# A change to a kernel

A Trainium2 kernel in raw Bass. Each change is traced through the code before it is run; then its result is given, and at the end why.

## The inputs

From the reference program:

~~~python
D_MODEL = 1024
BATCH = 1
SEQ = 256
DEPTH = 1
DEC_BATCH = 8
DEC_SEQ = 8
PAST_LEN = 2048
PAGE_SIZE = 128
HEAD_DIM = 64
MIX_WIDTH = D_MODEL
CONV_CH = MIX_WIDTH // 4
CONV_K = 31
NSA_HEADS = MIX_WIDTH // 2 // HEAD_DIM
NSA_KV_HEADS = max(1, NSA_HEADS // 4)
GQA_GROUP = NSA_HEADS // NSA_KV_HEADS
CMP_BLOCK = 64
SEL_BLOCK = 64
N_SEL = 16
WINDOW = 512
Q_BLOCK = 64
FORCE_SCORE = 1e4
RET_HEADS = MIX_WIDTH // 4 // HEAD_DIM
RET_CHUNK = 128
N_EXPERTS = 32
TOP_K = 4
D_FF = D_MODEL
SWIGLU_LIMIT = 7.0
SWIGLU_ALPHA = 1.702
MOE_BLOCK = 128
PLE_DIM = 256
DEEPNORM_ALPHA = (2 * DEPTH) ** 0.25
DEEPNORM_BETA = (8 * DEPTH) ** -0.25
LN_EPS = 1e-5
NEG_INF = -1e30
TINY = 1e-30
COL_CONV = 2 * CONV_CH
COL_Q = NSA_HEADS * HEAD_DIM
COL_KV = 6 * NSA_KV_HEADS * HEAD_DIM
COL_GATE = 3 * NSA_HEADS
COL_RET = 4 * RET_HEADS * HEAD_DIM
IN_COLS = COL_CONV + COL_Q + COL_KV + COL_GATE + COL_RET
kernel_name = 'hybrid_conv_nsa_retention_moe_decoder_step'
~~~

The reference program's inputs, by name, type and shape:

~~~text
x_prompt: float32 [1, 256, 1024]
x_sample: float32 [8, 8, 1024]
p_prompt: float32 [1, 1, 256, 256]
p_sample: float32 [1, 8, 8, 256]
cache_nsa_kv: float32 [1, 160, 128, 4, 2, 64]
cache_win_kv: float32 [1, 8, 512, 2, 2, 64]
state_ret: float32 [1, 8, 4, 64, 64]
state_conv: float32 [1, 8, 30, 256]
page_table: int32 [8, 16]
w_in: float32 [1, 1024, 2840]
w_out: float32 [1, 1024, 1024]
conv_w: float32 [1, 31, 256]
conv_b: float32 [1, 256]
conv_ln_g: float32 [1, 256]
conv_ln_b: float32 [1, 256]
ret_norm_g: float32 [1, 256]
ln1_g: float32 [1, 1024]
ln1_b: float32 [1, 1024]
w_router: float32 [1, 1024, 32]
b_router: float32 [1, 32]
w_up: float32 [1, 32, 1024, 2048]
b_up: float32 [1, 32, 2048]
w_down: float32 [1, 32, 1024, 1024]
b_down: float32 [1, 32, 1024]
w_ple: float32 [1, 256, 1024]
w_plg: float32 [1, 1024, 1024]
ln2_g: float32 [1, 1024]
ln2_b: float32 [1, 1024]
~~~

## The kernel

This version passes the check below. Parts that the changes do not touch are left out, as marked.

~~~python
import math
F = 4
D, NPR, NB, TS = 1024, 256, 8, 8
NSM = NB * TS
NT = NPR + NSM
KT = D // 128
HD, HEADS, KV, GQ = 64, 8, 2, 4
PAST, PAGE = 2048, 128
NPG = PAST // PAGE
WIN = 512
RH, CC, CK = 4, 256, 31
NE, TOPK, FF, PLE = 32, 4, 1024, 256
CAP = 128
ROUNDS = -(-NT // CAP)
ENTRY = 16
HALF = CAP // 2
ALPHA = 2 ** 0.25
EPS, TINY, NEG = 1e-5, 1e-30, -1e30
LIMIT, SALPHA = 7.0, 1.702
MT = [128, 128, 64]
# ... lines 21 to 26 stand in the diff
                 tabcmp=32, pick=4 * 128, headmask=24)
    late = dict(distp=384, distcmp=2 * 4, dmask=RH * 128, dmask_s=RH * 64, qdec=2 * 128, qmask=2 * NB * 64)
    out, ends = {}, []
    for group in (sizes, late):
        at = 0
        for k, n in group.items():
            out[k] = (at, n)
            at += n
        ends.append(at)
# ... lines 36 to 39 left out
def constants():
    import numpy as np
    lay, n, n_late, late = const_layout()
    early, retention = np.zeros((128, n), np.float32), np.zeros((128, n_late), np.float32)
# ... lines 44 to 61 left out
    ds = q[None, :] - q[:, None]
# ... lines 63 to 89 left out
    d0, d1 = p[:, None] - k0, 128 + p[:, None] - k1
    put("distp", np.concatenate([np.where(d0 >= 0, d0, far), np.where(d1 >= 0, d1, far)], 1))
    ce = (np.arange(4) + 1) * 64 - 1
    dc = np.arange(256)[:, None] - ce[None, :]
    dc = np.where(dc >= 0, dc, far)
# ... lines 95 to 101 stand in the diff
    for p in range(4):
        out += [("pt", p, 0)] + ([("oT", p - 1)] if p else []) + [("pt", p, q) for q in range(1, 6)]
        if p < 3:
            out += [("sw", p + 1, c) for c in range(6)] + [("sc", p + 1)]
        out += [("o", p)]
# ... lines 107 to 128 left out
def build(nc, A, O):
# ... lines 130 to 134 left out
    MUL, ADD, SUB, MAXOP = ALU.mult, ALU.add, ALU.subtract, ALU.max
    JOB = jobs()
    LAY, NCONST, NLATE, LATE = const_layout()
    TE, VE, SE, GE = nc.tensor, nc.vector, nc.scalar, nc.gpsimd
    ctx = ExitStack()
    with ctx:
        def sem(name):
            return ctx.enter_context(nc.semaphore(name))
        def many(name, n):
            return [sem(f"{name}{k}") for k in range(n)]
        SLOT = 2048
        YCOLS = 2 * D + 3 * 128
        SIZE = 52960 - 8 * SLOT - YCOLS
        early_part = ctx.enter_context(nc.sbuf_tensor("early", [128, 8 * SLOT], f32))
        y_part = ctx.enter_context(nc.sbuf_tensor("y_part", [128, YCOLS], f32))
        arena = ctx.enter_context(nc.sbuf_tensor("arena", [128, SIZE], f32))
        page_ids = ctx.enter_context(nc.sbuf_tensor("page_ids", [1, NB * NPG], i32))
# ... lines 152 to 156 left out
        conv_w = ctx.enter_context(nc.sbuf_tensor("conv_w", [128, 2, CK + 1], f32))
        psum = ctx.enter_context(nc.psum_tensor("psum", [128, 8, 512], f32))
        def split(a, dims):
            if len(dims) == 1:
                return a
            names = "abcd"[:len(dims)]
            return a.rearrange(f"p ({' '.join(names)}) -> p {' '.join(names)}",
                               **{x: d for x, d in zip(names, dims)})
        class Cut:
            def __init__(self, at, end, of=None):
                self.at, self.end, self.of = at, end, arena if of is None else of
            def take(self, *dims):
                a = self.of[:, self.at:self.at + math.prod(dims)]
                self.at += math.prod(dims)
                assert self.at <= self.end, (dims, self.at, self.end)
                return split(a, dims)
        U0 = 4 * SLOT
        C0 = U0 + NTILE * NT
# ... lines 175 to 178 left out
        slots01, slots23 = Cut(0, U0).take(2, NPG, 2, 128), ec0.take(2, NPG, 2, 128)
        cmp_slot = ec0.take(2, NPG, 2, 128)
        sel_slot = [slots01[:, 0], slots01[:, 1], slots23[:, 0], slots23[:, 1], cmp_slot[:, 0], cmp_slot[:, 1],
                    slots01[:, 0], slots01[:, 1]]
        w_out = Cut(0, U0).take(KT, D)
        w_plg = Cut(0, 4 * SLOT, early_part).take(KT, D)
        w_ple = Cut(4 * SLOT, 5 * SLOT, early_part).take(2, D)
        late_sb = early_part[:, 5 * SLOT:5 * SLOT + NLATE]
        assert NLATE <= 2 * SLOT
        retc = Cut(7 * SLOT, 8 * SLOT, early_part)
        s_in, q_wide = retc.take(2, NB, 64), retc.take(2, NB, 64)
        uT = Cut(U0, C0).take(NTILE, NT)
        early_sb = arena[:, C0:C0 + NCONST]
        def const(name, *dims):
            o, n = LAY[name]
            return split((late_sb if name in LATE else early_sb)[:, o:o + n], dims or (n,))
        ident, ones = const("ident"), const("ones")
# ... lines 196 to 201 stand in the diff
        hT = mixT
        xc = Cut(X0, SIZE)
        w_in = Cut(X0 + 3 * 1024, SIZE).take(4, KT, 128)
        win = xc.take(4, 2, 512)
        PT = xc.take(22, 128)
        assert xc.at <= X0 + 3072 + 4096
        xc.at = X0 + 3072 + 4096
        convP, convS, convY = xc.take(2, CK - 1 + NPR), xc.take(2, NB, CK - 1 + TS), xc.take(2, NT)
        vecs = xc.take(3, CC)
        cm, vcr = xc.take(NB, 2, 32), xc.take(2, 128)
        pc2 = Cut(X0, X0 + 3072 + 4096)
# ... lines 213 to 215 left out
        v_wide = Cut(X0, X0 + 2048).take(RH, NB, 64)
        sm = xc
        cmp_p = sm.take(2, 4)
        pcm, pgc, score, score2, score3 = sm.take(32), sm.take(32), sm.take(40), sm.take(40), sm.take(40)
        selb, st = sm.take(32), sm.take(32)
        gsig, gs, gtmp = sm.take(3, 24), sm.take(4, 3), split(PT[:, 0, 0:96], (4, 24))
# ... lines 222 to 225 left out
        stats, mv, rstd = er.take(4, 6), er.take(4, 2), er.take(4)
        su = Cut(U0 + 11 * NT, C0)
        S, Qbd, Vnew, o_rows = su.take(2688), su.take(NB, 64), su.take(2, 128), su.take(128)
        fac_pair = er.take(4, 2)
        ru = Cut(U0 + 11 * NT, C0)
# ... lines 231 to 238 stand in the diff
        ec = Cut(X0, SIZE)
        wr, br, hu, pT, xg = ec.take(KT, NE), ec.take(2, NE), ec.take(2 * FF), ec.take(2, NT), ec.take(D)
        gg, uu = ec.take(8, CAP), ec.take(8, CAP)
        bup = ec.take(NE, 16)
        NI = ROUNDS * NE
# ... lines 244 to 253 left out
        hidden = split(hu, (2, FF))
# ... lines 255 to 282 left out
        const_in, late_in, x_in, ids_in = sem("const_in"), sem("late_in"), sem("x_in"), sem("ids_in")
        w_in_here, cmp_here, sel_here = many("w_in_here", 4), many("cmp_here", 2), many("sel_here", NB)
        odd_here = many("odd_here", 2)
        batch_means = sem("batch_means")
        conv_in, vec_in, wout_in, plg_in, ple_in = sem("conv_in"), sem("vec_in"), sem("wout_in"), sem("plg_in"), sem("ple_in")
        sin_in, xrow_in, ln1_in, ln2_in, moe_in = sem("sin_in"), sem("xrow_in"), sem("ln1_in"), sem("ln2_in"), sem("moe_in")
        vnew_in = sem("vnew_in")
        conv_e, conv_ready = sem("conv_e"), sem("conv_ready")
        gsig_ready, qbd_ready = sem("gsig_ready"), sem("qbd_ready")
        means_ready, cmp_max, cmp_exp, pcm_ready = sem("means_ready"), sem("cmp_max"), sem("cmp_exp"), sem("pcm_ready")
        pgc_ready = sem("pgc_ready")
        s_max, s_exp = sem("s_max"), sem("s_exp")
        pmean_ready, pc_max, pc_exp, pc_ready = sem("pmean_ready"), sem("pc_max"), sem("pc_exp"), sem("pc_ready")
        p_max, p_exp, p_fac, p_scaled = sem("p_max"), sem("p_exp"), sem("p_fac"), sem("p_scaled")
        kd_ready, qd_ready, rets_ready = sem("kd_ready"), sem("qd_ready"), sem("rets_ready")
        ret_e, ret_done, convn_in, conv_sig, mix_ready = sem("ret_e"), sem("ret_done"), sem("convn_in"), sem("conv_sig"), sem("mix_ready")
        states_ready = sem("states_ready")
        h_ready, top_ready, top_exp, sig_e = sem("h_ready"), sem("top_ready"), sem("top_exp"), sem("sig_e")
        mask_ready, G_ready, items_ready, rank_ready = sem("mask_ready"), sem("G_ready"), sem("items_ready"), sem("rank_ready")
        w_here, up_used, down_used = many("w_here", 12), sem("up_used"), sem("down_used")
        h_stored, slots_clear, entries_in, flat_ready = sem("h_stored"), sem("slots_clear"), sem("entries_in"), sem("flat_ready")
        slots_full, xg_clear, xg_here = sem("slots_full"), sem("xg_clear"), sem("xg_here")
        x_turned, x_ready = sem("x_turned"), sem("x_ready")
        hu_ready, hu_turned, turned_read, g_ready, e_ready, act_ready = sem("hu_ready"), sem("hu_turned"), sem("turned_read"), sem("g_ready"), sem("e_ready"), sem("act_ready")
        gates_ready = sem("gates_ready")
        listed_ready = sem("listed_ready")
        slots_here, low_ready, out_full, out_read = sem("slots_here"), sem("low_ready"), sem("out_full"), sem("out_read")
        wo_shifted = sem("wo_shifted")
        sum_ready, square_ready, var2_ready, std2_ready, y_mean = sem("sum_ready"), sem("square_ready"), sem("var2_ready"), sem("std2_ready"), sem("y_mean")
# ... lines 312 to 318 stand in the diff
            return psum[:, bank(job), :]
        def full(eng, job):
            eng.wait_ge(bank_full[bank(job)], JOB[job] // 8 + 1)
        def freed(eng, job):
            eng.wait_ge(bank_free[bank(job)], JOB[job] // 8 + 1)
# ... lines 324 to 326 left out
        def steps(eng, s, start=0):
            n = [0]
            def seen(ins):
                n[0] += 1
                ins.then_inc(s, 1)
# ... lines 332 to 338 stand in the diff
            regs = [eng.alloc_register(f"page{n}") for n in range(4)]
            def page_loads(b, dst, part, here):
                with eng.Fori(0, NPG // 4) as k:
                    eng.load(regs, page_ids[0:1, bass.ds(k * 4 + b * NPG, 4)])
                    pages = [eng.snap(reg, min_val=0, max_val=A["pages"].shape[0] - 1) for reg in regs]
                    for n, page in enumerate(pages):
                        eng.dma_start(dst[:, bass.ds(k * 1024 + n * 256, 256)],
                                      A["pages"][bass.ds(page, 1), :, part * 256:part * 256 + 256].rearrange("a p n -> (a p) n"))\
                            .then_inc(here, 16)
            return page_loads
        def four_pages(eng):
            regs = [eng.alloc_register(f"four{n}") for n in range(4)]
            def load(b, k, here):
                at, dst = b * NPG + k * 4, sel_slot[b].rearrange("p a b c -> p (a b c)")
                eng.load(regs, page_ids[0:1, at:at + 4])
                for n, reg in enumerate(regs):
                    page = eng.snap(reg, min_val=0, max_val=A["pages"].shape[0] - 1)
                    eng.dma_start(dst[:, k * 1024 + n * 256:k * 1024 + n * 256 + 256],
                                  A["pages"][bass.ds(page, 1), :, 256:512].rearrange("a p n -> (a p) n")).then_inc(here, 16)
# ... lines 358 to 382 stand in the diff
            sel_load(page_loads, 6)
            full(sp, ("o", 1))
# ... lines 385 to 390 stand in the diff
            sp.dma_start(w_ple, A["w_ple"]).then_inc(ple_in, 16)
            full(sp, ("o", 3))
            sp.dma_start(w_out, A["w_out"]).then_inc(wout_in, 16)
            full(sp, ("po", 1, 3))
            sp.dma_start(pT, A["pT"]).then_inc(ple_in, 16)
            freed(sp, ("rS_s", 1))
            sp.dma_start(acc[:, 0:2], A["x_rows"][0:256].rearrange("(m p) d -> p m d", p=128)).then_inc(xrow_in, 16)
            sp.dma_start(acc[0:64, 2], A["x_rows"][256:320]).then_inc(xrow_in, 16)
            up = A["w_up"].rearrange("e (k p) n -> e k p n", p=128)
            down = A["w_down"].rearrange("e (k a p) n -> e k p a n", p=128, a=2)
            def load_up(e, k):
                src = up[e, k] if isinstance(e, int) else up[bass.ds(e, 1), k].rearrange("e p n -> (e p) n")
                sp.dma_start(chunk_in[k], src).then_inc(w_here[k], 16)
            def load_down(e, c):
                dst = chunk_in[8 + c].rearrange("p (a n) -> p a n", a=2)
                src = down[e, c] if isinstance(e, int) else down[bass.ds(e, 1), c].rearrange("e p a n -> (e p) a n")
                sp.dma_start(dst, src).then_inc(w_here[8 + c], 16)
            sp.wait_ge(rows_out, 16 * 13)
            sp.wait_ge(conv_out, 48)
            full(sp, ("mx", 2))
            sp.dma_start(ln, A["ln"][:, 0:2]).then_inc(ln1_in, 16)
            sp.dma_start(wr, A["w_router"]).then_inc(moe_in, 16)
            sp.dma_start(br, A["b_router"]).then_inc(moe_in, 16)
            sp.dma_start(bup, A["b_up"]).then_inc(moe_in, 16)
            for n in range(3):
                sp.dma_start(bdn[n * NE:(n + 1) * NE, :], A["b_down"]).then_inc(moe_in, 16)
            sp.dma_start(entries, A["entries"]).then_inc(entries_in, 16)
# ... lines 418 to 431 left out
            sp.dma_start(ln2, A["ln"][:, 2:4]).then_inc(ln2_in, 16)
# ... lines 433 to 460 left out
        def _(pe):
            def mm(out, lhsT, rhs, start, stop):
                return TE.matmul(out, lhsT, rhs, start=start, stop=stop, skip_group_check=True)
            def turn(out, in_):
                return TE.transpose(out, in_, ident[0:in_.shape[0], 0:in_.shape[0]])
            def close(ins, job):
                ins.then_inc(bank_full[bank(job)], 1)
# ... lines 468 to 479 stand in the diff
                freed(pe, ("proj", j))
            for m in range(3):
                for what, tiles in (("rowsA", (TCK, TCV, TSK, TSV)), ("rowsB", (TWK, TWV, TGATE)),
                                    ("rowsC", (TRV, TRV + 1, TRG, TRG + 1)), ("rowsD", (TRK, TRK + 1))):
                    job = (what, m)
                    open_bank(pe, job)
                    for n, t in enumerate(tiles):
                        K = 24 if t == TGATE else 128
                        last = turn(ps(job)[0:MT[m], n * 128:n * 128 + K], uT[0:K, t, tok(m)])
# ... lines 489 to 491 left out
            for p in range(4):
                last = mm(ps(("gates",))[:, 24 * p:24 * p + 24], const("pick", 4, 128)[0:64, p], gsig[0:64, 2], True, True)
# ... lines 494 to 496 left out
            def sample_cmp(p):
                job = ("sc", p)
                open_bank(pe, job)
                pe.wait_ge(batch_means, 2 * p + 2)
# ... lines 501 to 514 left out
            def sample_scores(p):
                for c in range(6):
                    job = ("sw", p, c)
                    open_bank(pe, job)
                    for b2 in range(2):
                        b = 2 * p + b2
                        pe.wait_ge(sel_here[b], 16 if b in (5, 7) else 16 * (NPG + 1))
                        if b in (5, 7):
                            pe.wait_ge(odd_here[b // 2 - 2], 16 * NPG)
# ... lines 524 to 536 left out
            def part_of_output(p, values, begin, end):
                for n in range(begin, end):
                    v, rows, t = values[n]
# ... lines 540 to 663 left out
            for c in range(3):
# ... lines 665 to 682 left out
                for hp in range(2):
                    for z in range(2):
                        hh = 2 * hp + z
                        last = mm(ps(("ro", c, z))[0:M, hh * 64:hh * 64 + 64], attT[0:M, hh, 0:M], rvR[0:M, c, hh * 64:hh * 64 + 64], True, c != 1)
                        if hp and c != 1:
                            close(last, ("ro", c, z))
                    if c == 1:
                        for z in range(2):
                            hh = 2 * hp + z
                            last = mm(ps(("ro", c, z))[0:M, hh * 64:hh * 64 + 64], q_dec[head(hh), hh // 2], S1[head(hh), hh // 2], False, True)
                            if hp:
                                close(last, ("ro", c, z))
                if c < 2:
                    job = ("rS", c)
                    open_bank(pe, job)
                    pe.wait_ge(kd_ready, c + 1)
                    for hh in range(RH):
                        last = mm(ps(job)[head(hh), (hh // 2) * 64:(hh // 2) * 64 + 64], kd[:, hh * 64:hh * 64 + 64],
# ... lines 701 to 707 stand in the diff
                    last = turn(ps(job)[0:MT[c], k * 128:k * 128 + 128], convY[:, k, tok(c)])
                close(last, job)
            for z in range(2):
                open_bank(pe, ("ri", z))
            for hp in range(2):
                for b in range(NB):
                    for z in range(2):
                        job, hh = ("ri", z), 2 * hp + z
                        last = mm(ps(job)[0:64, hh * 64:hh * 64 + 64], q_wide[head(hh), hh // 2, b],
                                  s_in[head(hh), hh // 2, b], b == 0, b == NB - 1)
                        if hp and b == NB - 1:
                            close(last, job)
            for hp in range(2):
                job = ("rS_s", hp)
                open_bank(pe, job)
                for hh in (2 * hp, 2 * hp + 1):
                    last = mm(ps(job)[head(hh), :], kd[0:64, hh * 64:hh * 64 + 64], v_wide[0:64, hh], True, True)
# ... lines 725 to 733 left out
            for m in range(3):
# ... lines 735 to 737 left out
                for k in range(4):
                    src = (convR if k < 2 else retR)[0:MT[m], m, (k % 2) * 128:(k % 2) * 128 + 128]
# ... lines 740 to 823 left out
            for m in range(3):
                for c in range(2):
                    job, at = ("bd", m, c), NE * ((2 * m + c) % 3)
# ... lines 827 to 887 left out
            def item(i, begin, end):
                here = is_many(i)
# ... lines 890 to 929 left out
            def last_rows(r):
# ... lines 931 to 933 left out
                here = is_many(i)
# ... lines 935 to 965 left out
            n_items = pe.value_load(items_i[0:1, 0:1], min_val=NE, max_val=NI)
# ... lines 967 to 972 left out
        def _(act):
            seen = steps(act, act_step)
            def root(n, v):
                act.wait_ge(var_ready, n + 1)
                SE.activation(v, v, ACT.Sqrt).then_inc(std_ready, 1)
            def take(job, *pairs):
                full(act, job)
# ... lines 980 to 1003 stand in the diff
                take(("rowsB", m), (kvR[0:M, m, 4:6], b[0:M, 0:256].rearrange("p (a b) -> p a b", a=2)),
                     (gateR[0:M, m], b[0:M, 256:280]))
                freed(act, ("rowsB", m))
                SE.activation(gsig[0:M, m], gateR[0:M, m], ACT.Sigmoid).then_inc(gsig_ready, 1)
                take(("rowsD", m), (rkR[0:M, m], ps(("rowsD", m))[0:M, 0:256]))
            freed(act, ("rowsA", 2))
            full(act, ("rowsD", 2))
            act.wait_ge(conv_ready, 1)
            act.dma_start(Vnew[0:64, 0], kvR[0:64, 2, 5]).then_inc(vnew_in, 16)
            act.dma_start(Vnew[64:128, 1], kvR[0:64, 2, 3]).then_inc(vnew_in, 16)
            def exp_s(p, n):
                a, b = ((0, 576), (576, 2688))[n]
                act.wait_ge(s_max, 2 * p + n + 1)
                SE.activation(S[:, a:b], S[:, a:b], ACT.Exp, bias=nmx[:, n + 1:n + 2],
                              accum_out=sums[:, n + 1:n + 2]).then_inc(s_exp, 1)
            pages_of = four_pages(act)
            for p in range(4):
                exp_s(p, 0)
                act.wait_ge(cmp_max, p + 1)
                SE.activation(st, st, ACT.Exp, bias=nmx[:, 0:1], accum_out=sums[:, 0:1]).then_inc(cmp_exp, 1)
                if p in (1, 2):
                    pages_of(2 * p + 3, 2, odd_here[p - 1])
                exp_s(p, 1)
                if p in (1, 2):
                    pages_of(2 * p + 3, 3, odd_here[p - 1])
                if p:
                    full(act, ("o", p - 1))
                take(("vc", p), (vcr[0:32], ps(("vc", p))[0:32, 0:256].rearrange("p (a b) -> p a b", a=2)))
                for q in (0, 2, 4):
                    take(("pt", p, q), (PT[:, 4 * q:4 * q + 4], ps(("pt", p, q)).rearrange("p (a b) -> p a b", a=4)))
                if p == 0:
                    act.wait_ge(batch_means, NB)
                if p < 2:
                    for k in range(2):
                        pages_of(2 * p + 5, k, odd_here[p])
            full(act, ("o", 3))
            take(("pcv",), (vcp[0:4], ps(("pcv",))[0:4, 0:128]))
            act.wait_ge(pc_max, 1)
            SE.activation(pcs, pcs, ACT.Exp).then_inc(pc_exp, 1)
            def soften(m):
                Kq = 128 * (m // 8 + 1)
                for b2 in range(2):
                    act.wait_ge(p_max, 2 * m + b2 + 1)
                    SE.activation(Sp[:, m % 4, b2, 0:Kq], Sp[:, m % 4, b2, 0:Kq], ACT.Exp, bias=nmxp[:, m % 4, b2:b2 + 1],
                                  accum_out=sump[:, m % 4, b2:b2 + 1]).then_inc(p_exp, 1)
            def scale_p(m):
                act.wait_ge(p_fac, m + 1)
                Kq = 128 * (m // 8 + 1)
                for b2 in range(2):
                    last = SE.activation(Sp[:, m % 4, b2, 0:Kq], Sp[:, m % 4, b2, 0:Kq], ACT.Copy, scale=facp[:, m % 4, b2:b2 + 1])
# ... lines 1054 to 1068 left out
            SE.activation(sig[:, 0:2], rgR[:, 0:2], ACT.Sigmoid).then_inc(ret_e, 1)
            SE.activation(sig[0:64, 2], rgR[0:64, 2], ACT.Sigmoid).then_inc(ret_e, 1)
# ... lines 1071 to 1074 left out
            for m in range(3):
# ... lines 1076 to 1078 left out
                SE.activation(sig[0:M, m], convR[0:M, m], ACT.Sigmoid).then_inc(conv_sig, 1)
            act.wait_ge(rows_out, 16 * 13)
# ... lines 1081 to 1094 left out
            SE.activation(sg[0:64, 0:512], ps(("wo", 2, 0))[64:128], ACT.Copy).then_inc(wo_shifted, 1)
# ... lines 1096 to 1100 left out
            for m in range(3):
                M = MT[m]
                act.wait_ge(top_ready, m + 1)
                SE.activation(g4[0:M, m], top8[0:M, m, 0:4], ACT.Exp, bias=neg_top[0:M, m:m + 1], accum_out=gsum[0:M, m:m + 1]).then_inc(top_exp, 1)
            def squash_gate(m):
                M = MT[m]
                for c in range(2):
# ... lines 1108 to 1111 left out
                    SE.activation(sg[0:M, 0:512], ps(job)[0:M], ACT.Sigmoid).then_inc(bank_free[bank(job)], 1)
            def rows_copy(i):
                act.wait_ge(x_turned, i + 1)
                SE.activation(x_sb.rearrange("p (a k) n -> p a (k n)", a=2), psum[:, 6:8, :], ACT.Copy).then_inc(x_ready, 1)
            def last_squash():
# ... lines 1117 to 1120 left out
                SE.activation(sg[0:64, 512:D], ps(job)[64:128], ACT.Sigmoid).then_inc(bank_free[bank(job)], 1)
            squash_gate(0)
            squash_gate(1)
            act.wait_ge(rows_out, 16 * 13)
# ... lines 1125 to 1128 left out
            def hidden_copy(i, many_slots):
                with act.If(many_slots > 0):
                    act.wait_ge(up_used, i * 8 + 8)
                    SE.activation(hidden.rearrange("p g (b n) -> p (g b) n", b=2), psum[:, 0:4, :], ACT.Copy).then_inc(hu_ready, 1)
                with act.If(many_slots < 1):
                    act.wait_ge(up_used, i * 8 + 8)
                    SE.activation(hidden[:, 0].rearrange("p (b n) -> p b n", b=2), psum[:, 0:2, :], ACT.Copy).then_inc(hu_ready, 1)
# ... lines 1136 to 1145 left out
            def squash(i, many_slots):
                with act.If(many_slots > 0):
                    act.wait_ge(g_ready, i + 1)
                    SE.activation(act_sb, gg, ACT.Sigmoid, scale=SALPHA).then_inc(e_ready, 1)
                with act.If(many_slots < 1):
                    act.wait_ge(g_ready, i + 1)
                    SE.activation(act_sb[:, :, 0:HALF], gg[:, :, 0:HALF], ACT.Sigmoid, scale=SALPHA).then_inc(e_ready, 1)
            def item(i, end):
                here = is_many(i)
# ... lines 1155 to 1174 left out
            def statistics():
                for m in range(3):
# ... lines 1177 to 1179 left out
                    SE.activation(spare, acc[0:M, m], ACT.Copy, scale=-1.0 / D, accum_out=mean).then_inc(y_mean, 1)
                    act.wait_ge(y_mean, m + 1)
                    SE.activation(spare, acc[0:M, m], ACT.Square, bias=mean, accum_out=y_sq[0:M, m:m + 1]).then_inc(square_ready, 1)
                    act.wait_ge(var2_ready, m + 1)
                    SE.activation(y_std[0:M, m:m + 1], y_sq[0:M, m:m + 1], ACT.Sqrt).then_inc(std2_ready, 1)
# ... lines 1185 to 1195 left out
        def _(dve):
            seen = steps(dve, dve_step)
            def take(job, *pairs):
                full(dve, job)
                for dst, src in pairs:
                    last = VE.tensor_copy(dst, src)
                last.then_inc(bank_free[bank(job)], 1)
                freed(dve, job)
# ... lines 1204 to 1209 left out
            def normed(seen, src, dst, n, width, mvt, stt, rs):
                for k in range(n):
                    w = width // n
                    seen(VE.bn_stats(stt[:, k], src[:, k * w:(k + 1) * w]))
                seen(VE.bn_aggr(mvt, stt[:, 0:n]))
                inverse_root(seen, rs, mvt[:, 1:2])
                seen(VE.tensor_scalar(dst, src, mvt[:, 0:1], rs, SUB, MUL))
            for k in range(2):
                VE.memset(convP[:, k, 0:CK - 1], 0.0)
            seen(VE.memset(score, -1.0))
            def cache_means(b):
                dve.wait_ge(cmp_here[b % 2], 16 * NPG * (b // 2 + 1))
                for kind in range(2):
                    last = VE.tensor_reduce(cm[:, b, kind].rearrange("p (a b) -> p a b", b=2),
# ... lines 1224 to 1242 stand in the diff
                take(("rowsA", m), (kvR[0:M, m, 0:4], a[0:M].rearrange("p (a b) -> p a b", a=4)))
                take(("rowsC", m), (rvR[0:M, m], c[0:M, 0:256]), (rgR[0:M, m], c[0:M, 256:512]))
            for kind, t in enumerate((TCK, TCV)):
                seen(VE.tensor_reduce(cmp_p[:, kind], uT[:, t, 0:NPR].rearrange("p (n s) -> p n s", s=64), AX, ADD))
            VE.tensor_scalar(cmp_p, cmp_p, 1.0 / 64, None, MUL).then_inc(pmean_ready, 1)
# ... lines 1248 to 1251 left out
            for g in range(2):
                gp = slice(g * 64, g * 64 + 64)
                last = VE.tensor_copy(Qbd[gp, :, g * 32:g * 32 + 32].rearrange("p b (i t) -> p b i t", t=TS),
                                      uT[gp, TQ:TQ + 4, NPR:NT].rearrange("p i (b t) -> p b i t", t=TS))
# ... lines 1256 to 1265 left out
            def add_bias(p):
                if p:
                    full(dve, ("pt", p - 1, 5))
                for c in range(6):
# ... lines 1270 to 1275 left out
                    else:
                        at = 640 + 512 * (c - 2)
# ... lines 1278 to 1299 left out
            def select(p):
                job = ("imp", p)
                full(dve, job)
                VE.tensor_copy(score[:, 1:31], ps(job)[:, 1:31]).then_inc(bank_free[bank(job)], 1)
# ... lines 1304 to 1326 left out
            def take_output(p):
                src = ps(("oT", p))[:, 0:128].rearrange("p (b g i t) -> p b g i t", b=2, g=2, i=4)
                cols = slice(NPR + 16 * p, NPR + 16 * p + 16)
                full(dve, ("oT", p))
                for g in range(2):
                    gp = slice(g * 64, g * 64 + 64)
                    last = VE.tensor_copy(mixT[gp, 2:6, cols].rearrange("p i (b t) -> p i b t", b=2),
                                          src[gp, :, g].rearrange("p b i t -> p i b t"))
                last.then_inc(bank_free[bank(("oT", p))], 1)
# ... lines 1336 to 1345 stand in the diff
                    take(("pt", p, q), (PT[:, 4 * q:4 * q + 4], ps(("pt", p, q)).rearrange("p (a b) -> p a b", a=4)))
                b = ps(("pt", p, 5))
                take(("pt", p, 5), (PT[:, 20], b[:, 0:128]), (PT[0:32, 21], b[0:32, 128:256]))
                factor(p, 1)
# ... lines 1350 to 1433 left out
            def conv_norm(m):
# ... lines 1435 to 1438 left out
                VE.tensor_tensor(convR[0:M, m], convR[0:M, m], vecs[0:M, 1], ADD).then_inc(convn_in, 1)
            dve.wait_ge(vec_in, 16)
            for c in range(2):
# ... lines 1442 to 1445 left out
                if c:
                    full(dve, ("ro", 0, 1))
                    VE.tensor_tensor(q_dec, uT[:, TRQ:TRQ + 2, 128:256], const("qdec", 2, 128), MUL).then_inc(qd_ready, 1)
# ... lines 1449 to 1564 left out
            def place(m):
# ... lines 1566 to 1570 left out
                at = rank[0:M, m]
# ... lines 1572 to 1669 left out
            dve.wait_ge(rows_out, 16 * 13)
# ... lines 1671 to 1683 left out
            def hidden_rows(i, e, many_slots):
# ... lines 1685 to 1692 left out
                def rows(n):
# ... lines 1694 to 1696 left out
                    VE.tensor_scalar(u, u, LIMIT, -LIMIT, ALU.min, MAXOP).then_inc(dve_loop, 4)
                    dve.wait_ge(g_ready, i + 1)
                    dve.wait_ge(dve_loop, i * LINKS + 4)
                    VE.scalar_tensor_tensor(out=u, in0=u, scalar=1.0, in1=g, op0=ADD, op1=MUL).then_inc(dve_loop, 6)
                    dve.wait_ge(dve_loop, i * LINKS + LINKS)
# ... lines 1702 to 1788 left out
            n_items = dve.value_load(items_i[0:1, 0:1], min_val=NE, max_val=NI)
# ... lines 1790 to 1792 left out
            with dve.If(n_items > NE):
# ... lines 1794 to 1796 left out
                    add_round(1)
                    stream(2)
                    finish(2)
                with dve.If(n_items < 2 * NE + 1):
# ... lines 1801 to 1841 stand in the diff
            freed(pool, ("rS_s", 1))
            pool.dma_start(O["ret_s"], s_in).then_inc(states_out, 16)
            pool.wait_ge(entries_in, 16)
            pool.wait_ge(slots_clear, 16)
            pool.wait_ge(xg_clear, 1)
            for m in range(3):
                pool.wait_ge(flat_ready, m + 1)
                for k in range(TOPK):
                    pool.indirect_dma_start(out=slot_dram, out_offset=bass.IndirectOffsetOnAxis(ap=flat_i[0:MT[m], m, k:k + 1], axis=0),
# ... lines 1851 to 1855 left out
            def gather(i):
                pool.indirect_dma_start(out=xg, out_offset=None, in_=h_dram,
                                        in_offset=bass.IndirectOffsetOnAxis(ap=listed[:, i:i + 1] if i else slots[:, 0, 0:1].bitcast(u32), axis=0),
                                        bounds_check=NT - 1, oob_is_err=False).then_inc(xg_here, 16)
# ... lines 1860 to 1875 left out
            for m in range(3):
                pool.wait_ge(y_out, m + 1)
                pool.dma_start(O["y"][m * 128:m * 128 + MT[m]], acc[0:MT[m], m]).then_inc(y_stored, 16)
            pool.wait_ge(conv_out, 48)
            pool.wait_ge(wincopy_out, 16)
            pool.wait_ge(rows_out, 16 * 13)
# ... lines 1882 to 1884 left out
def lay_out(x):
# ... lines 1886 to 1888 left out
    rows = np.concatenate([a["x_prompt"].reshape(NPR, D), a["x_sample"].reshape(NSM, D)])
    pr = np.concatenate([a["p_prompt"].reshape(NPR, PLE), a["p_sample"].reshape(NSM, PLE)])
    w = a["w_in"][0]
    at = {}
    o = 0
    for name, n in (("a", 256), ("g", 256), ("q", 512), ("kv", 768), ("gate", 24), ("rq", 256), ("rk", 256), ("rv", 256), ("rg", 256)):
        at[name] = w[:, o:o + n]
# ... lines 1896 to 1902 left out
    w_in = cols.reshape(KT, 128, NTILE, 128).transpose(2, 1, 0, 3)
    cache = a["cache_nsa_kv"][0].reshape(-1, PAGE, 4, 128)
    pages = np.stack([cache[:, :, 0].transpose(0, 2, 1), cache[:, :, 1].transpose(0, 2, 1),
# ... lines 1906 to 1916 left out
    early, late = constants()
# ... lines 1918 to 1921 left out
    out = dict(
        xT=ktiles(c(rows.T)), pT=ktiles(c(pr.T)), x_rows=rows, w_in=w_in, pages=pages.reshape(len(cache), 128, 512),
# ... lines 1924 to 1928 left out
        state_conv=a["state_conv"][0].transpose(2, 0, 1).reshape(2, 128, NB, CK - 1).transpose(1, 0, 2, 3),
        conv_w=cw.T.reshape(2, 128, CK + 1).transpose(1, 0, 2),
        state_ret=a["state_ret"][0].reshape(NB, 2, 2, 64, 64).transpose(2, 3, 1, 0, 4).reshape(128, 2, NB, 64),
        vecs=spread(np.stack([a["conv_ln_g"][0], a["conv_ln_b"][0], a["ret_norm_g"][0]])),
        ln=spread(np.stack([a["ln1_g"][0], a["ln1_b"][0], a["ln2_g"][0], a["ln2_b"][0]])),
        early=early, late=late,
        empty=np.full((CAP * ROUNDS * NE, ENTRY), 1 << 24, np.int32), entries=entries)
    return {k: c(v) for k, v in out.items()}
OUTPUTS = dict(y=(NT, D), nsa_p=(NPR, 4, 128), nsa_s=(NSM, 4, 128), win_p=(NPR, 2, 128), win_s=(NB, WIN, 256),
               ret_p=(128, 2, 64), ret_s=(128, 2, NB, 64), conv_p=(128, 2, CK - 1), conv_s=(128, 2, NB, CK - 1))
def kernel(**inputs):
# ... lines 1940 to 1945 left out
    A = {k: nc.dram_tensor(f"in_{k}", v.shape, mybir.dt.from_np(v.dtype), kind="ExternalInput").ap() for k, v in arrays.items()}
    O = {k: nc.dram_tensor(f"out_{k}", s, mybir.dt.float32, kind="ExternalOutput").ap() for k, s in OUTPUTS.items()}
    build(nc, A, O)
    run = run_bass_kernel_spmd(nc, [{f"in_{k}": v for k, v in arrays.items()}], core_ids=[0])
# ... lines 1950 to 1958 left out
~~~

## The check

Each version is built for the chip and then run in the instruction-level simulator with its race detector on. The run must end, and the outputs must be finite and agree with the reference within bounds. A version can fail by a data race, a semaphore race, a deadlock, NaN or inf, wrong values, a read of memory that it has not written, or a refusal by the build. The simulator fills memory that was never written with NaN and refuses most reads of bytes that still belong to an earlier tile.

## Change 1, to the kernel above

~~~diff
--- before.py
+++ after.py
@@ -21,6 +21,7 @@
 SPACED = [4 + 5 * k for k in range(6)]
 TQ, TCK, TSK, TWK, TRQ, TRK, TA, TG, TCV, TSV, TWV, TGATE, TRV, TRG = 0, 4, 5, 6, 7, 9, 11, 13, 15, 16, 17, 18, 19, 21
 NTILE = 23
+ORDER = [TG, TG + 1, TA, TA + 1] + [t for t in range(NTILE) if not TA <= t < TG + 2]
 def const_layout():
     sizes = dict(ident=128, lower=128, ones=128, headsum=128, iota=128, kdec=RH, kdec_s=RH,
                  cdec=2, cdec_s=2, bmask=NB, tabwin=WIN, tabsel=WIN, chunkbase=4, tabnew=4 * 128,
@@ -95,7 +96,7 @@
     put("distcmp", np.stack([dc[:128], dc[128:]], 1))
     return early, retention
 def jobs():
-    out = [("proj", j) for j in range(NTILE)]
+    out = [("proj", j) for j in ORDER]
     out += [(w, m) for m in range(3) for w in ("rowsA", "rowsB", "rowsC", "rowsD")]
     out += [("gates",)]
     out += [("sw", 0, c) for c in range(6)] + [("sc", 0), ("imp", 0), ("vc", 0)]
@@ -196,6 +197,7 @@
         rc = Cut(R0, M0)
         er = Cut(0, YCOLS, y_part)
         kvR, gateR = er.take(3, 6, 128), er.take(3, 24)
+        conv_state = split(y_part[:, 0:2 * NB * (CK - 1)], (2, NB, CK - 1))
         rvR, rgR, rkR = rc.take(3, 256), rc.take(3, 256), rc.take(3, 256)
         xT = Cut(M0, X0).take(KT, NT)
         mixT = Cut(M0, X0).take(KT, NT)
@@ -231,8 +233,7 @@
         attT, q_dec, kd = ru.take(RH, 128), ru.take(2, 128), ru.take(256)
         S1, S2 = ru.take(2, 64), ru.take(2, 64)
         retR, convR, sig = ru.take(3, 256), ru.take(3, 256), ru.take(3, 256)
-        conv_t = Cut(C0 - NPR, C0).take(NPR)
-        assert ru.at <= C0 - NPR and su.at <= C0 - NPR
+        assert ru.at <= C0 and su.at <= C0
         acc = Cut(U0, C0).take(3, D)
         h = Cut(U0 + 3 * D, C0).take(3, D)
         ln = Cut(R0, M0).take(2, D)
@@ -312,7 +313,7 @@
         y_stored, var_ready, std_ready = sem("y_stored"), sem("var_ready"), sem("std_ready")
         y_ready, y_out = sem("y_ready"), sem("y_out")
         rows_out, states_out, wincopy_out, conv_out = sem("rows_out"), sem("states_out"), sem("wincopy_out"), sem("conv_out")
-        dve_step, act_step, pool_step, dve_loop, dve_tail = sem("dve_step"), sem("act_step"), sem("pool_step"), sem("dve_loop"), sem("dve_tail")
+        dve_step, act_step, conv_step, dve_loop, dve_tail = sem("dve_step"), sem("act_step"), sem("conv_step"), sem("dve_loop"), sem("dve_tail")
         def bank(job):
             return JOB[job] % 8
         def ps(job):
@@ -332,7 +333,7 @@
                 eng.wait_ge(s, start + n[0])
             seen.count = n
             return seen
-        CONV_STEPS = 2 * 2 * (1 + 2 * (CK - 1))
+        CONV_STEPS = 2 * 2 * CK
         NSLOPE = [-(2.0 ** -(hh + 1)) for hh in range(HEADS)]
         block = ctx.enter_context(nc.Block())
         def page_loader(eng):
@@ -358,25 +359,35 @@
             return load
         def sel_load(page_loads, b):
             page_loads(b, sel_slot[b].rearrange("p a b c -> p (a b c)"), 1, sel_here[b])
+        def cmp_load(eng, page_loads, b):
+            if b >= 2:
+                eng.wait_ge(batch_means, b - 1)
+            page_loads(b, cmp_slot[:, b % 2].rearrange("p a b c -> p (a b c)"), 0, cmp_here[b % 2])
         def window_load(eng, b):
             eng.dma_start(win[:, b % 4], A["windows"][b]).then_inc(sel_here[b], 16)
         @block.sync
         def _(sp):
             sp.dma_start(page_ids[:, :], A["page_table"]).then_inc(ids_in, 16)
             page_loads = page_loader(sp)
-            def cmp_load(b):
-                if b >= 2:
-                    sp.wait_ge(batch_means, b - 1)
-                page_loads(b, cmp_slot[:, b % 2].rearrange("p a b c -> p (a b c)"), 0, cmp_here[b % 2])
             sp.wait_ge(ids_in, 16)
             sp.wait_ge(x_in, 16)
-            sp.wait_ge(w_in_here[0], 16)
+            sp.dma_start(conv_state, A["state_conv"]).then_inc(conv_in, 16)
+            sp.dma_start(conv_w[:, :, :], A["conv_w"]).then_inc(conv_in, 16)
+            cmp_load(sp, page_loads, 0)
+            for b in range(3):
+                window_load(sp, b)
+            cmp_load(sp, page_loads, 2)
             sp.dma_start(early_sb, A["early"]).then_inc(const_in, 16)
+            cmp_load(sp, page_loads, 4)
+            cmp_load(sp, page_loads, 6)
+            sp.dma_start(vecs, A["vecs"]).then_inc(vec_in, 16)
+            full(sp, ("proj", ORDER[-1]))
+            window_load(sp, 3)
+            sp.wait_ge(batch_means, NB - 1)
+            sel_load(page_loads, 4)
+            sp.wait_ge(batch_means, NB)
+            sel_load(page_loads, 5)
             sp.dma_start(slot_dram, A["empty"]).then_inc(slots_clear, 16)
-            for b in range(NB):
-                cmp_load(b)
-            sp.wait_ge(batch_means, NB)
-            sel_load(page_loads, 4)
             full(sp, ("o", 0))
             window_load(sp, 4)
             window_load(sp, 5)
@@ -385,6 +396,16 @@
             window_load(sp, 6)
             window_load(sp, 7)
             sp.dma_start(w_plg, A["w_plg"]).then_inc(plg_in, 16)
+            for m in range(3):
+                for w in ("rowsA", "rowsB"):
+                    freed(sp, (w, m))
+            for m in range(2):
+                sp.dma_start(O["nsa_p"][m * 128:m * 128 + 128], kvR[:, m, 0:4]).then_inc(rows_out, 16)
+                sp.dma_start(O["win_p"][m * 128:m * 128 + 128], kvR[:, m, 4:6]).then_inc(rows_out, 16)
+            sp.dma_start(O["nsa_s"], kvR[0:64, 2, 0:4]).then_inc(rows_out, 16)
+            for b in range(NB):
+                rows = kvR[b * TS:(b + 1) * TS, 2, 4:6].rearrange("p a b -> p (a b)")
+                sp.dma_start(O["win_s"][b, WIN - TS:WIN], rows).then_inc(rows_out, 16)
             full(sp, ("o", 2))
             sp.dma_start(late_sb, A["late"]).then_inc(late_in, 16)
             sp.dma_start(s_in, A["state_ret"]).then_inc(sin_in, 16)
@@ -468,12 +489,12 @@
             def tok(m):
                 return slice(m * 128, m * 128 + MT[m])
             pe.wait_ge(x_in, 16)
-            for j in range(NTILE):
+            for n, j in enumerate(ORDER):
                 job = ("proj", j)
                 open_bank(pe, job)
-                pe.wait_ge(w_in_here[j % 4], 16 * (j // 4 + 1))
+                pe.wait_ge(w_in_here[n % 4], 16 * (n // 4 + 1))
                 for k in range(KT):
-                    last = mm(ps(job)[:, 0:NT], w_in[:, j % 4, k], xT[:, k], k == 0, k == KT - 1)
+                    last = mm(ps(job)[:, 0:NT], w_in[:, n % 4, k], xT[:, k], k == 0, k == KT - 1)
                 close(last, job)
             pe.wait_ge(const_in, 16)
             for j in range(NTILE):
@@ -701,7 +722,7 @@
                                   rvR[:, c, hh * 64:hh * 64 + 64], True, True)
                     close(last, job)
                 if c == 0:
-                    pe.wait_ge(pool_step, CONV_STEPS)
+                    pe.wait_ge(conv_step, CONV_STEPS)
                 job = ("cv", c)
                 open_bank(pe, job)
                 for k in range(2):
@@ -980,24 +1001,35 @@
                 for dst, src in pairs:
                     last = SE.activation(dst, src, ACT.Copy)
                 last.then_inc(bank_free[bank(job)], 1)
-            def tile_load(j):
-                act.dma_start(w_in[:, j % 4], A["w_in"][j]).then_inc(w_in_here[j % 4], 16)
+            def tile_load(n):
+                act.dma_start(w_in[:, n % 4], A["w_in"][ORDER[n]]).then_inc(w_in_here[n % 4], 16)
+            page_regs = [act.alloc_register(f"sel_page{n}") for n in range(4)]
+            def page_group(n):
+                b, k = n // 4, n % 4
+                act.load(page_regs, page_ids[0:1, b * NPG + k * 4:b * NPG + k * 4 + 4])
+                for q in range(4):
+                    page = act.snap(page_regs[q], min_val=0, max_val=A["pages"].shape[0] - 1)
+                    act.dma_start(sel_slot[b][:, k * 4 + q].rearrange("p a b -> p (a b)"),
+                                  A["pages"][bass.ds(page, 1), :, 256:512].rearrange("a p n -> (a p) n")).then_inc(sel_here[b], 16)
             act.dma_start(xT, A["xT"]).then_inc(x_in, 16)
-            for j in range(4):
-                tile_load(j)
-            act.dma_start(convS[:, 0, :, 0:CK - 1], A["state_conv"][:, 0]).then_inc(conv_in, 16)
-            act.dma_start(convS[:, 1, :, 0:CK - 1], A["state_conv"][:, 1]).then_inc(conv_in, 16)
-            act.dma_start(conv_w[:, :, :], A["conv_w"]).then_inc(conv_in, 16)
-            act.dma_start(vecs, A["vecs"]).then_inc(vec_in, 16)
-            for j in range(NTILE):
+            for n in range(4):
+                tile_load(n)
+            for n, j in enumerate(ORDER):
                 full(act, ("proj", j))
                 scale = 0.125 if j in (TQ, TQ + 1, TQ + 2, TQ + 3, TRK, TRK + 1) else 1.0
                 SE.activation(uT[:, j], ps(("proj", j))[:, 0:NT], ACT.Copy, scale=scale).then_inc(bank_free[bank(("proj", j))], 1)
-                if j + 4 < NTILE:
-                    tile_load(j + 4)
-            freed(act, ("proj", TG))
-            freed(act, ("proj", TG + 1))
-            SE.activation(uT[:, TG:TG + 2], uT[:, TG:TG + 2], ACT.Sigmoid).then_inc(conv_e, 1)
+                if n + 4 < NTILE:
+                    tile_load(n + 4)
+                if n == 3:
+                    act.wait_ge(conv_in, 32)
+                    SE.activation(convS[:, 0, :, 0:CK - 1], conv_state[:, 0], ACT.Copy)
+                    SE.activation(convS[:, 1, :, 0:CK - 1], conv_state[:, 1], ACT.Copy)
+                    freed(act, ("proj", TG))
+                    freed(act, ("proj", TG + 1))
+                    SE.activation(uT[:, TG:TG + 2], uT[:, TG:TG + 2], ACT.Sigmoid).then_inc(conv_e, 1)
+                    act.wait_ge(ids_in, 16)
+                if 7 <= n:
+                    page_group(n - 7)
             for m in range(3):
                 M = MT[m]
                 b = ps(("rowsB", m))
@@ -1224,19 +1256,33 @@
                                             cmp_slot[:, b % 2, :, kind].rearrange("p a (b s) -> p a b s", b=2), AX, ADD)
                 seen(last)
                 VE.tensor_scalar(cm[:, b], cm[:, b], 1.0 / 64, None, MUL).then_inc(batch_means, 1)
-            for b in range(6):
-                cache_means(b)
-            seen(VE.memset(score[:, 0:1], 1e4))
-            seen(VE.memset(score[:, 31:33], 1e4))
             dve.wait_ge(conv_e, 1)
             freed(dve, ("proj", TA))
             freed(dve, ("proj", TA + 1))
-            dve.wait_ge(conv_in, 48)
+            dve.wait_ge(conv_in, 32)
             VE.tensor_tensor(convP[:, :, CK - 1:], uT[:, TA:TA + 2, 0:NPR], uT[:, TG:TG + 2, 0:NPR], MUL)
             for k in range(2):
                 last = VE.tensor_tensor(convS[:, k, :, CK - 1:], uT[:, TA + k, NPR:NT].rearrange("p (b t) -> p b t", t=TS),
                                         uT[:, TG + k, NPR:NT].rearrange("p (b t) -> p b t", t=TS), MUL)
             last.then_inc(conv_ready, 1)
+            def conv_taps(taps):
+                for t in taps:
+                    for k in range(2):
+                        for n, (dst, src) in enumerate(((convY[:, k, 0:NPR], convP[:, k, t:t + NPR]),
+                                                        (convY[:, k, NPR:NT].rearrange("p (b t) -> p b t", t=TS), convS[:, k, :, t:t + TS]))):
+                            step = 4 * t + 2 * k + n
+                            if t:
+                                dve.wait_ge(conv_step, step - 3)
+                                ins = VE.scalar_tensor_tensor(out=dst, in0=src, scalar=conv_w[:, k, t:t + 1], in1=dst, op0=MUL, op1=ADD)
+                            else:
+                                ins = VE.tensor_scalar(dst, src, conv_w[:, k, 0:1], conv_w[:, k, CK:CK + 1], MUL, ADD)
+                            ins.then_inc(conv_step, 1)
+            dve.wait_ge(conv_ready, 1)
+            for b in range(NB):
+                conv_taps(range(4 * b, min(4 * b + 4, CK)))
+                cache_means(b)
+            seen(VE.memset(score[:, 0:1], 1e4))
+            seen(VE.memset(score[:, 31:33], 1e4))
             for m in range(3):
                 M = MT[m]
                 a, c = ps(("rowsA", m)), ps(("rowsC", m))
@@ -1336,10 +1382,7 @@
             add_bias(0)
             compressed(0)
             select(0)
-            cache_means(6)
             for p in range(4):
-                if p == 0:
-                    cache_means(7)
                 if p:
                     take_output(p - 1)
                 for q in (1, 3):
@@ -1801,41 +1844,16 @@
                     finish(1)
         @block.gpsimd
         def _(pool):
-            seen = steps(pool, pool_step)
             pool.wait_ge(ids_in, 16)
             pool.wait_ge(x_in, 16)
             page_loads = page_loader(pool)
-            for b in range(4):
-                sel_load(page_loads, b)
-                if b == 3:
-                    full(pool, ("proj", NTILE - 1))
-                window_load(pool, b)
-            pool.wait_ge(conv_in, 48)
+            for b in (1, 3, 5, 7):
+                cmp_load(pool, page_loads, b)
             pool.wait_ge(conv_ready, 1)
-            full(pool, ("rowsC", 2))
-            for k in range(2):
-                parts = [(convY[:, k, 0:NPR], conv_t, lambda t, k=k: convP[:, k, t:t + NPR]),
-                         (convY[:, k, NPR:NT].rearrange("p (b t) -> p b t", t=TS),
-                          conv_t[:, 0:NSM].rearrange("p (b t) -> p b t", t=TS), lambda t, k=k: convS[:, k, :, t:t + TS])]
-                for dst, tmp, src in parts:
-                    seen(GE.tensor_scalar(dst, src(0), conv_w[:, k, 0:1], conv_w[:, k, CK:CK + 1], MUL, ADD))
-                    for t in range(1, CK):
-                        seen(GE.tensor_scalar(tmp, src(t), conv_w[:, k, t:t + 1], None, MUL))
-                        seen(GE.tensor_tensor(dst, dst, tmp, ADD))
             pool.dma_start(O["conv_p"], convP[:, :, NPR:NPR + CK - 1]).then_inc(conv_out, 16)
             for k in range(2):
                 pool.dma_start(O["conv_s"][:, k], convS[:, k, :, TS:TS + CK - 1]).then_inc(conv_out, 16)
             pool.dma_start(O["win_s"][:, 0:WIN - TS], A["cache_win"][:, TS:WIN]).then_inc(wincopy_out, 16)
-            for m in range(3):
-                for w in ("rowsA", "rowsB"):
-                    freed(pool, (w, m))
-            for m in range(2):
-                pool.dma_start(O["nsa_p"][m * 128:m * 128 + 128], kvR[:, m, 0:4]).then_inc(rows_out, 16)
-                pool.dma_start(O["win_p"][m * 128:m * 128 + 128], kvR[:, m, 4:6]).then_inc(rows_out, 16)
-            pool.dma_start(O["nsa_s"], kvR[0:64, 2, 0:4]).then_inc(rows_out, 16)
-            for b in range(NB):
-                rows = kvR[b * TS:(b + 1) * TS, 2, 4:6].rearrange("p a b -> p (a b)")
-                pool.dma_start(O["win_s"][b, WIN - TS:WIN], rows).then_inc(rows_out, 16)
             freed(pool, ("rS", 1))
             pool.dma_start(O["ret_p"], S2).then_inc(states_out, 16)
             freed(pool, ("rS_s", 0))
~~~

### Trace

1. Hunks in order.
- `ORDER` puts the four gate/value tiles first; `jobs()` numbers the proj jobs by it (JOB, banks).
- `conv_state` is a view of y_part columns 0:480, over `kvR`.
- `conv_t` goes; the asserts become `<= C0`.
- `pool_step` becomes `conv_step`; `CONV_STEPS` becomes 2·2·31 = 124.
- `cmp_load(eng, ...)` is shared. SP takes even b, windows 0 to 3, early, vecs, `sel_load` 4 and now 5.
- The nsa/win row stores from `kvR` move from Pool to SP.
- PE: the projection loop runs over `ORDER`, and the "cv" wait is on `conv_step`.
- ACT: `tile_load(n)`, copies of the conv state, an earlier sigmoid, `page_group` for b 0 to 3.
- DVE: conv taps interleaved with all eight `cache_means`; the calls for 6 and 7 move there.
- Pool: loads odd cmp batches; its taps and select loads are gone.

2. ORDER: is it a permutation ending in 22? [13,14,11,12], then 0..10, then 15..22, gives 4+11+8 = 23 tiles. The tile at position n goes to slot n%4 on both sides. n=0 waits w_in_here[0] ≥ 16, n=12 waits slot 0 ≥ 64, and n=22 waits slot 2 ≥ 96 (positions 2,6,..,22 are six loads). ACT refills slot n%4 after `full` of job n, so PE has read it. Job index 22 belongs to tile 22, and the banks agree.

3. `conv_state`: the load raises conv_in by 16 and conv_w by 16. ACT waits 32 before its copies and DVE waits 32, which is the whole count. `kvR` later overwrites these bytes. The ACT rowsB writes go to `kvR[:, m, 4:6]`, columns 512 and up, outside these 480. The DVE rowsA writes come after `dve.wait_ge(conv_e, 1)`, raised by the sigmoid behind both copies on ACT, whose queue the Trainium skill ("PSUM — Partial Sum Buffer") calls strict FIFO. All 480 columns are written before the read, on all 128 partitions. Closed.

4. Sigmoid: ACT waits `freed` on TG and TG+1 before reading uT, so its own writes have landed. DVE waits conv_e, then `freed` on TA and TA+1. TA and TA+1 are n=2 and 3, copied before the conv block. convS history columns come from ACT before conv_e. DVE then waits conv_ready, so its own products have landed before the taps.

5. Taps: step = 4t+2k+n. t=0 makes steps 0..3. At t=1, k=0, n=0, step 4 waits ≥ 1, which is exactly the completion of step 0 on the same dst. A middle trip, t=15, k=1, n=0, is step 62 and waits 59, so step 58 is complete. The last, t=30, k=1, n=1, is step 123 and waits 120, so step 119 is complete. The total of 124 equals `CONV_STEPS`. The ranges 0-3, ..., 28-30 cover 31 taps. `scalar_tensor_tensor` takes SBUF operands and a [128,1] scalar on the same partitions, which is legal on VectorE. PE waits for 124 before transposing convY.

6. cmp pages: b=0 (SP) and b=1 (Pool) start free. b=2 waits batch_means ≥ 1, so `cache_means(0)` has left half 0. b=7 waits ≥ 6, so `cache_means(5)` has left half 1. DVE waits cmp_here[b%2] ≥ 256·(b//2+1), which is the full count of that half, and each half now has one issuing engine. Both issuers wait ids_in first. Closed.

7. Is there a cycle? SP stops at batch_means 1 before loading early. `cache_means(0)` needs the taps, hence conv_e, hence n=3 of the projection and conv_in, whose two loads SP issued beforehand. PE needs const_in only after all projections. Pool's b=3 waits batch_means 2 and needs nothing from Pool beyond b=1. No cycle appears.

8. Windows 0 to 2 occupy X0..X0+3072, below `w_in` at X0+3072. Window 3 lands on w_in slot 0 and waits `full(sp, ("proj", ORDER[-1]))`, so every PE read there is done. Slots 0..3: `page_group(n-7)` for n=7..22 gives groups 0..15, four pages each, 256 on sel_here[b]. Adding the window's 16 gives 272 = 16·17, PE's wait. ACT waited ids_in at n=3. Good.

9. Removing `conv_t` frees tile 22's bytes. The Vnew DMA waits `full(("rowsD", 2))` and conv_ready, and its bytes start 3200 past tile 11, inside tile 21, by then read by PE. The row stores on SP wait `freed` for every rowsA and rowsB. They number 4+1+8 = 13, matching `16 * 13`.

10. Batches 4 and up. SP waits batch_means ≥ 7, so `cache_means(6)` is done, and `sel_load(page_loads, 4)` may fill cmp_slot[0]. SP then waits ≥ 8 and does `sel_load(page_loads, 5)` into `cmp_slot[:, 1]`, raising sel_here[5] by 16 for each of 16 pages. Who else writes sel_slot[5]? ACT still has `if p < 2: for k in range(2): pages_of(2 * p + 5, k, odd_here[p])`; p=0 gives b=5, k=0,1. It also has `pages_of(2 * p + 3, 2, odd_here[p - 1])` and its k=3 twin; p=1 gives b=5, k=2,3. So ACT writes all sixteen pages of sel_slot[5] as well, columns 0..4095, the very bytes SP writes.

11. Does anything order the two writers? ACT's guard before k=0 is `act.wait_ge(batch_means, NB)`, the same event that releases SP's load. No printed wait of ACT is on sel_here[5], and SP does not wait on odd_here before its load. Both go through HWDGE to the same SDMA engines. The Trainium skill ("DMA: Bandwidth & Descriptors") says two DMAs are ordered only by waiting on the first's completion semaphore. The values are equal, yet the writes overlap without order.

12. The reader: for b=5 PE waits `sel_here[b], 16` and `odd_here[0]` ≥ 256. Previously the 16 could only be window 5. Now it can be met by any one of SP's sixteen page loads, so window 5, into win[:, 1], is no longer guarded by it, and neither are the remaining SP page writes into sel_slot[5]. That adds a write-against-read race on `win[:, 1]`: the wait is now too low to cover window 5. Batch 7 has no such duplicate: SP loads only 4, 5 and 6.

13. Weighing. The conv move, the reordering and the cmp split hold. The double load of batch 5 puts two unordered writers on the same SBUF bytes on every run. That overlap is met at p=0 and p=1, before PE's wait on sel_here[5] at p=2. The values would probably still come out right, so the forecast is a report from the race detector, a data race first, with a semaphore race as the second candidate.

Verdict before the run: it fails with a data race (chance of passing: 5 in 100).

### Result

The version failed with a data race.

~~~text
RaceCondition: Single-core race (core 0)
WRITE(early) without proper synchronization with prior op WRITE(early) that updates sel_here5 to 16, but this WRITE only waited on sel_here5 >= 0. Both are SDMA packets (numbered per (queue, engine) ring, over the whole run, in the order their producers registered them): prior is packets on HWDGE queue of SP (qSPDynamicHW) engines 0,1,2,3,4,5,6,7,8,9,10,11,12,13,14,15 (#89 on engine 0); current is packets on HWDGE queue of Activation (qActDynamicHW) engines 0,1,2,3,4,5,6,7,8,9,10,11,12,13,14,15 (#90 on engine 0): different DMA queues, and nothing but a waited semaphore orders packets across qu [cut]
Prior Instruction I-461 :  SP DMACopy out=[dt.float32@early_set:R[SP_tmp_453][[16384, 128], [1, 256]], R64[SP_bcreg0_lo:SP_bcreg0_hi]] in=[dt.float32@in_pages_set:R[SP_tmp_459][[512, 128], [1, 256]], R64[SP_bcreg0_lo:SP_bcreg0_hi]] queue=qSPDynamicHW mode=Copy oob_is_err=True cce_op=AluOpType.bypass single_packet=False ant_dge_precooked=True  update:S[sel_here5]+=16
Current Instruction I-7859 : ACT DMACopy out=[dt.float32@early_set+12288:[[16384, 128], [1, 256]], R64[Activation_bcreg0_lo:Activation_bcreg0_hi]] in=[dt.float32@in_pages_set:R[Activation_tmp_7857][[512, 128], [1, 256]], R64[Activation_bcreg0_lo:Activation_bcreg0_hi]] queue=qActDynamicHW mode=Copy oob_is_err=True cce_op=AluOpType.bypass single_packet=False ant_dge_precooked=True  update:S[odd_here0]+=16
~~~

## Trying a fix

Steps 10 to 12 found it: prior SP I-461, raising sel_here5 to 16, comes from `sel_load(page_loads, 5)`; current ACT I-7859, raising odd_here0, writes early+12288, the start of `sel_slot[5]`. The cut message names different queues. ACT's existing load already suffices, so SP's copy goes.

~~~diff
--- before.py
+++ after.py
@@ -387,5 +387,4 @@
             sel_load(page_loads, 4)
             sp.wait_ge(batch_means, NB)
-            sel_load(page_loads, 5)
             sp.dma_start(slot_dram, A["empty"]).then_inc(slots_clear, 16)
             full(sp, ("o", 0))
~~~

ACT alone now fills `sel_slot[5]`: four groups of four pages give `odd_here[0]` 256, behind `batch_means` at 8. Only window 5 raises `sel_here[5]`, so PE's 16 guards it again. Batch 4 keeps 256 plus 16, which is 272. The remaining wait for `NB` on SP is harmless and satisfiable. The risk is a second fault after ACT's first trip, perhaps around the moved row stores or left-out tile reuse; the printed guards make that unlikely. Chance of passing: 87 in 100.

The patched version passed the check.

The run confirms that removing SP's duplicate load clears the race; the patched version was not run on a chip. The patch cures the fault and gives up SP's load of batch 5, while the rest of the change stays. "ACT alone now fills `sel_slot[5]`" holds for batch 5's selected pages: Pool's odd `cmp_load` calls fill that half earlier. Placing early+12288 at its start rests on the left-out definition of `ec0`.

## Why change 1 failed

The rule is in the message, "different DMA queues, and nothing but a waited semaphore orders packets"; the Trainium skill ("DMA: Bandwidth & Descriptors") agrees. In the kernel before the change ACT was the only loader of batch 5's selected pages, behind `batch_means`.

On a chip (not run), this pair writes equal bytes. However, SP's sixteen loads also raise `sel_here[5]`, so PE's wait for 16 no longer proves that window 5 landed. Whether that ever harms values is unclear.

The trace in hindsight. The forecast was right. Steps 10 and 11 decided it, and the message bears them out. Sixteen pages of 256 columns make 4096, batch 5 is read at p=2, and the tap, window and row-store counts hold (124, 272 and 13).

The result settles the write-write pair. It does not test step 12's second fault, PE's `sel_here[5]` wait that no longer covers window 5, because the run stopped at the first race. The patched version lacks that fault too, because only window 5 now raises `sel_here[5]`.

To carry over. When a load is moved to another engine or added there, list every remaining loader of the same bytes, expanding index forms such as `2 * p + 5` and `2 * p + 3`. Where two loaders remain, drop one, or have the later one issued behind a wait that covers the earlier one's full completion. Then recount what each semaphore receives against the reader's threshold.
